# A change to a kernel

A Trainium2 kernel in raw Bass. Each change is traced through the code before it is run; then its result is given, and at the end why.

## The inputs

From the reference program:

~~~python
D_MODEL = 2048
BATCH = 1
SEQ = 256
DEPTH = 2
DEC_BATCH = 1
DEC_SEQ = 64
PAST_LEN = 128
CHUNK = 64
N_META = 16
ROPE_THETA = 10000.0
EPS = 1e-6
Q_BLOCK = 128
N_AB = (DEPTH + 1) // 2
N_CD = DEPTH // 2
A_HEADS = 8
A_KV_HEADS = 2
A_HEAD_DIM = D_MODEL // 2 // A_HEADS
IDX_HEADS = 16
IDX_DIM = 64
TOPK_MAX = 256
B_HEADS = 8
B_Q_RANK = D_MODEL // 4
B_KV_RANK = D_MODEL // 8
B_NOPE = 128
B_ROPE = 64
B_V = D_MODEL // 2 // B_HEADS
C_WIDTH = D_MODEL // 2
C_BLOCKS = 8
C_BLOCK = C_WIDTH // C_BLOCKS
CONV_W = 4
RG_C = 8.0
D_HEADS = 4
D_KDIM = D_MODEL // 2 // D_HEADS
D_VDIM = 256
D_FF = 4 * D_MODEL
AB_SPLITS = [A_HEADS * A_HEAD_DIM, A_KV_HEADS * A_HEAD_DIM, A_KV_HEADS * A_HEAD_DIM,
             IDX_HEADS * IDX_DIM, IDX_DIM, IDX_HEADS, B_Q_RANK, B_KV_RANK, B_ROPE]
AB_IN = sum(AB_SPLITS)
AB_OUT = A_HEADS * A_HEAD_DIM + B_HEADS * B_V
CD_SPLITS = [C_WIDTH, C_WIDTH, D_HEADS * D_KDIM, D_HEADS * D_KDIM, D_HEADS * D_VDIM, D_HEADS * D_VDIM]
~~~

The reference program's inputs, by name, type and shape:

~~~text
x_prompt: float32 [1, 256, 2048]
x_sample: float32 [1, 64, 2048]
cache_a_k: float32 [1, 1, 128, 2, 128]
cache_a_v: float32 [1, 1, 128, 2, 128]
cache_a_kidx: float32 [1, 1, 128, 64]
cache_b_latent: float32 [1, 1, 128, 256]
cache_b_krope: float32 [1, 1, 128, 64]
state_c_conv: float32 [1, 1, 3, 1024]
state_c_h: float32 [1, 1, 1024]
state_d_s: float32 [1, 1, 4, 256, 256]
meta_tokens: float32 [16, 2048]
norm_mix: float32 [2, 2048]
norm_mlp: float32 [2, 2048]
ab_w_in: float32 [1, 2048, 3472]
ab_w_out: float32 [1, 2048, 2048]
a_q_norm: float32 [1, 128]
a_k_norm: float32 [1, 128]
b_q_lat_norm: float32 [1, 512]
b_w_uq: float32 [1, 512, 1536]
b_kv_lat_norm: float32 [1, 256]
b_w_ukv: float32 [1, 256, 2048]
b_qn_norm: float32 [1, 128]
b_qr_norm: float32 [1, 64]
b_kn_norm: float32 [1, 128]
b_kr_norm: float32 [1, 64]
cd_w_in: float32 [1, 2048, 6144]
cd_w_out: float32 [1, 2048, 2048]
c_conv_w: float32 [1, 4, 1024]
c_conv_b: float32 [1, 1024]
c_gate_a_w: float32 [1, 8, 128, 128]
c_gate_a_b: float32 [1, 1024]
c_gate_x_w: float32 [1, 8, 128, 128]
c_gate_x_b: float32 [1, 1024]
c_lambda: float32 [1, 1024]
d_out_norm: float32 [1, 256]
mlp_w_up: float32 [2, 2048, 8192]
mlp_w_down: float32 [2, 8192, 2048]
~~~

## The kernel

This version passes the check below. Parts that the changes do not touch are left out, as marked.

~~~python
from contextlib import ExitStack
import numpy as np
import concourse.bass as bass
from concourse import mybir
F32 = mybir.dt.float32
F32R = mybir.dt.float32r
ACT = mybir.ActivationFunctionType
ALU = mybir.AluOpType
P = 128
D = 2048
KT = D // P
NS_TOK, NMETA, SEQ = 64, 16, 256
TP = NMETA + SEQ
T = NS_TOK + TP
PAST = 128
KEYS = PAST + T
CHUNK = 64
EPS = 1e-6
UNIT = 1024
CU = 8
NR = 4
U_ABIN, N_ABIN = 0, 7
U_UQ = U_ABIN + CU * N_ABIN
U_KN = U_UQ + 6
U_V = U_KN + 2
U_ABOUT = U_V + 2
U_MLP0 = U_ABOUT + 4 * CU
U_CDIN, N_CDIN = U_MLP0 + 32 * CU, 12
GATE_CHUNKS, GATE_AT = (2, 3, 4, 5), 6
U_CDOUT = U_CDIN + N_CDIN * CU + len(GATE_CHUNKS)
U_MLP1 = U_CDOUT + 4 * CU
N_UNITS = U_MLP1 + 32 * CU
G_ABIN = 0
G_ABOUT = G_ABIN + N_ABIN
G_MLP0 = G_ABOUT + 4
G_CDIN = G_MLP0 + 32
G_CDOUT = G_CDIN + N_CDIN
G_MLP1 = G_CDOUT + 4
G_END = G_MLP1 + 32
KA, KK, WI, QI, CKV, VA, CQ, QA = 0, 2, 3, 4, 12, 14, 16, 20
CX, CG, DK, DQ, DV, DG = 0, 8, 16, 24, 32, 40
def cd_chunk(c):
    return U_CDIN + CU * c + sum(g < c for g in GATE_CHUNKS), CU + (c in GATE_CHUNKS)
QT = [(0, 0, 208), (80, 128, 336), (208, 128, 464)]
SEG = [0, 208, 416, 752]
QN = [(0, 80), (80, 208), (208, 336)]
KTILE = [(0, 128), (128, 208), (208, 336), (336, 464)]
TT = [(0, 80), (80, 208), (208, 336)]
SAMPLE = slice(NMETA, NMETA + NS_TOK)
I0, O0 = (NMETA, 80, 208), (0, 320, 576)
NPT = 704
TOPK_S, TOPK_P = (PAST + NS_TOK) // 4, SEQ // 4
NEG, TAKEN = -1e30, -3e38
GAIN = {}
# ... lines 55 to 61 left out
NGAIN = _n
GAMMA = [1.0 - 2.0 ** (-5.0 - h) for h in range(4)]
def at(i, per, c):
    if i is None:
        return c
    return i * per + c
class Chain:
    def __init__(self, eng, sem):
        self.eng, self.sem, self.n = eng, sem, 0
    def mark(self, ins):
        ins.then_inc(self.sem, 1)
        self.n += 1
        return self.n
    def need(self, n):
        self.eng.wait_ge(self.sem, n)
    def link(self, ins):
        self.need(self.mark(ins))
def build(nc, x_in, wstream, gains_in, cst_in, tabs_in, adm_in, ret_in, decq_in,
# ... lines 80 to 82 left out
    with ctx:
        def sem(name):
            return ctx.enter_context(nc.semaphore(name))
        base, end = 16512, 229344
        cur = [base]
        def keep(name, shape, dt=F32):
            t = nc.alloc_sbuf_tensor_at(name, shape, dt, offset=cur[0])
            cur[0] += int(np.prod(shape[1:])) * 4
            cur[0] = (cur[0] + 31) // 32 * 32
            return t
        def place(name, shape, offset, dt=F32):
            size = int(np.prod(shape[1:])) * 4
            assert offset % 32 == 0 and offset + size <= end, (name, offset, size, end)
            return nc.alloc_sbuf_tensor_at(name, shape, dt, offset=offset)
        TB = T * 4
        x = keep("x", [P, KT, T])
        stage = keep("stage", [P, NR, UNIT])
        w_hi = keep("w_hi", [P, NR, UNIT], F32R)
        w_lo = keep("w_lo", [P, NR, UNIT], F32R)
# ... lines 102 to 115 left out
        ident, ones = cst[:, 0, :], cst[:, 1, :]
        decq = place("decq", [P, 4, NS_TOK], tab_at + 2 * TB)
        A = cur[0]
        warm = place("warm", [P, 512], A + 30 * TB, F32R)
        xh = place("xh", [P, KT, T], A, F32R)
        xl = place("xl", [P, KT, T], A + KT * TB, F32R)
# ... lines 122 to 131 left out
        B = A + 2 * KT * TB
        zt = place("zt", [P, 28, T], B)
# ... lines 134 to 136 left out
        C = B + 28 * TB
# ... lines 138 to 142 left out
        W = C3 + 2 * KEYS * 4
# ... lines 144 to 152 left out
        ptb = place("ptb", [P, 2, 3, P], W + 9 * 1024 + 4096)
        V = W + 9 * 1024 + 4096 + 3072
        kA = place("kA", [P, 2, KEYS], V)
        kk = place("kk", [P, KEYS], V + 2 * KEYS * 4)
        vA = place("vA", [P, 4, 256], V + 3 * KEYS * 4)
        biasA = place("biasA", [P, SEG[3]], V + 3 * KEYS * 4 + 4096)
        sdm = place("sdm", [P, 2, T], V + 3 * KEYS * 4 + 4096 + SEG[3] * 4)
        vB = place("vB", [P, 4, 1024], V)
        pairrow = place("pairrow", [P, 4, P], V + 16384)
        hh = place("hh", [P, 16, T], B, F32R)
        hl = place("hl", [P, 16, T], B + 16 * TB, F32R)
        mt1 = place("mt1", [P, 4, T], B + 32 * TB)
        mt2 = place("mt2", [P, 4, T], B + 36 * TB)
        ssq = place("ssq", [P, 4, T], W)
        sst = place("sst", [P, 4, T], W + 4 * TB)
        z2 = place("z2", [P, 48, T], B)
        xs = place("xs", [P, KT, NS_TOK], B + DG * TB)
        t1 = place("t1", [P, 8, T], B + DG * TB)
        C1 = B + 48 * TB
# ... lines 172 to 192 left out
        PS = ctx.enter_context(nc.psum_tensor("PS", [P, 8, 512], F32))
        def gcol(name, i=0, rows=slice(0, P)):
            c = GAIN[name] + i
            return gains[rows, c:c + 1]
        stage_full = [sem(f"stage_full{i}") for i in range(NR)]
        hi_ready = sem("hi_ready")
        lo_ready = sem("lo_ready")
        unit_done = sem("unit_done")
        evac = sem("evac")
        w_first, hi_first, lo_first, warm_zero, xsq_ready = (
            [sem("w_first0"), sem("w_first1")], sem("hi_first"), sem("lo_first"), sem("warm_zero"), sem("xsq_ready"))
        const_in = sem("const_in")
        x_in_s, gains_in_s = [sem(f"x_in_s{i}") for i in range(10)], sem("gains_in_s")
        x_moved, y_outs = sem("x_moved"), sem("y_outs")
        past_in = sem("past_in")
        pad_zero = sem("pad_zero")
        xh_ready, xl_ready = sem("xh_ready"), sem("xl_ready")
        ssq_ready, ssum_done, rms_ready = sem("ssq_ready"), sem("ssum_done"), sem("rms_ready")
        dchain, pchain = sem("dchain"), sem("pchain")
        hh_ready, hl_ready, hsq_done = sem("hh_ready"), sem("hl_ready"), sem("hsq_done")
        latsq, latms, latsd, lat_ready, lath_ready, latl_ready = (
            sem("latsq"), sem("latms"), sem("latsd"), sem("lat_ready"), sem("lath_ready"),
            sem("latl_ready"))
        va_psum, tok_copied = sem("va_psum"), sem("tok_copied")
        k_sq, k_ms, k_psum, k_sd, k_rinv, k_turned = (sem("k_sq"), sem("k_ms"), sem("k_psum"), sem("k_sd"),
                                                      sem("k_rinv"), sem("k_turned"))
        qi_turned = sem("qi_turned")
        qa_sq, qa_ms, qa_sd, qa_rinv, qa_bc, qa_turned = (
            sem("qa_sq"), sem("qa_ms"), sem("qa_sd"), sem("qa_rinv"), sem("qa_bc"), sem("qa_turned"))
        qb_sq, qb_ms, qb_sd, qb_rinv, qb_bc, qb_turned = (
            sem("qb_sq"), sem("qb_ms"), sem("qb_sd"), sem("qb_rinv"), sem("qb_bc"), sem("qb_turned"))
        kn_raw, kn_sq, kn_ms, kn_sd, kn_rinv, kn_bc, kn_turned = (
            sem("kn_raw"), sem("kn_sq"), sem("kn_ms"), sem("kn_sd"), sem("kn_rinv"), sem("kn_bc"), sem("kn_turned"))
        kpad_ready, pair_ready = sem("kpad_ready"), sem("pair_ready")
        idx_psum, relu_ready, idx_added, bias_ready = (sem("idx_psum"), sem("relu_ready"),
                                                       sem("idx_added"), sem("bias_ready"))
        qkv_evac = sem("qkv_evac")
        sc_psum, smax, p_ready, pn_ready = sem("sc_psum"), sem("smax"), sem("p_ready"), sem("pn_ready")
        pt_psum, pta_ready, ptb_ready = sem("pt_psum"), sem("pta_ready"), sem("ptb_ready")
        o_psum, moh_ready, mol_ready = sem("o_psum"), sem("moh_ready"), sem("mol_ready")
        out_s = sem("out_s")
        tab2_in, cx_in, cx_copied, conv_outs = sem("tab2_in"), sem("cx_in"), sem("cx_copied"), sem("conv_outs")
        clast_ready, exp_ready, tanh_ready, asq_ready, w_ready = (
# ... lines 236 to 257 left out
        def halves(k):
            cs = (ALL, LIVE)[k // 2]
            t0 = (DK, DQ)[k // 2] + 4 * (k % 2)
            v = z2[:, t0:t0 + 4, :].rearrange("p (h e) t -> p h e t", e=2)
            cosb, sinb = (tab[:, i, cs].unsqueeze(1).to_broadcast([P, 2, cs.stop - cs.start]) for i in range(2))
            return v[:, :, 0, cs], v[:, :, 1, cs], cosb, sinb, rr[:, :, :, cs]
        X_FINAL = [0, G_MLP0, G_CDIN, G_MLP1]
        NORM_G = [G_ABIN, G_MLP0, G_CDIN, G_MLP1]
        X_PIECES = [(t, t + 1) for t in range(4)] + [(t, t + 2) for t in range(4, KT, 2)]
        ALL, LIVE = slice(0, T), slice(NMETA, T)
        COLS = [ALL, ALL, ALL, LIVE]
        MOVES = ((slice(0, NS_TOK), SAMPLE), (slice(NS_TOK, NS_TOK + NMETA), slice(0, NMETA)),
                 (slice(NMETA + NS_TOK, T),) * 2)
        CD_COLS = [ALL, ALL, LIVE, LIVE, ALL, ALL, LIVE, LIVE, ALL, ALL, LIVE, LIVE]
        def SB(n):
            return 4 * (1 - NORM_G[n] % 2) + 3
        IDX_AT = [(3, 4), (3, 5), (3, 6)] + [(4, k) for k in range(1, 6)]
        @block.sync
        def _(sp):
            def x_piece(i):
                a, b = X_PIECES[i]
                sp.dma_start(x[:, a:b], x_in[:, a:b]).then_inc(x_in_s[i], 16)
            for u in range(2):
                sp.dma_start(stage[:, u, 0:512], wstream[u, :, 0:512]).then_inc(w_first[u], 16)
                x_piece(2 * u)
                sp.dma_start(stage[:, u, 512:UNIT], wstream[u, :, 512:UNIT]).then_inc(stage_full[u], 16)
                x_piece(2 * u + 1)
            for u in range(2, CU):
                if u >= NR:
                    sp.wait_ge(lo_ready, u - NR + 1)
                sp.dma_start(stage[:, u % NR, :], wstream[u]).then_inc(stage_full[u % NR], 16)
                x_piece(u + 2)
            sp.dma_start(cst[:], cst_in).then_inc(const_in, 16)
            sp.wait_ge(lo_ready, CU - NR + 1)
            sp.dma_start(stage[:, 0, :], wstream[CU]).then_inc(stage_full[0], 16)
            sp.dma_start(tab[:], tabs_in[:, 0:4, :]).then_inc(const_in, 16)
            for s in range(1, NR):
                sp.wait_ge(lo_ready, CU + s + 1 - NR)
                sp.dma_start(stage[:, s, :], wstream[CU + s]).then_inc(stage_full[s], 16)
            with sp.Fori(CU // NR + 1, N_UNITS // NR) as i:
                for s in range(NR):
                    sp.wait_ge(lo_ready, i * NR + (s + 1 - NR))
                    sp.dma_start(stage[:, s, :], wstream[i * NR + s]).then_inc(stage_full[s], 16)
            for u in range(N_UNITS // NR * NR, N_UNITS):
                sp.wait_ge(lo_ready, u - NR + 1)
                sp.dma_start(stage[:, u % NR, :], wstream[u]).then_inc(stage_full[u % NR], 16)
        @block.scalar
        def _(act):
            def split(u, i=None, per=0):
                s = u % NR
                act.wait_ge(stage_full[s], at(i, 16 * per // NR, 16 * (u // NR + 1)))
                if u >= NR:
                    act.wait_ge(unit_done, at(i, per, u - NR + 1))
                act.activation(w_hi[:, s, :], stage[:, s, :], ACT.Copy).then_inc(hi_ready, 1)
            def step(u0, i=None, per=0, last=False, hook=None, each=None):
                for k in range(NR, CU + (0 if last else NR)):
                    split(u0 + k, i, per)
                    if hook and k == NR + 5:
                        hook()
                    if each:
                        each(k)
            def norm_tiles(n, t0, t1):
                for t in range(t0, t1):
                    for src, dst in MOVES if n == 2 else ((COLS[n],) * 2,):
                        e = act.activation(xh[:, t, dst], x[:, t, src], ACT.Copy, scale=gcol("norm", 16 * n + t))
                    e.then_inc(xh_ready, 1)
            def norm_ahead(n):
                def f(k):
                    if k == NR:
                        act.wait_ge(evac, X_FINAL[n] - 1)
                    if k < NR + 6:
                        norm_tiles(n, 2 * (k - NR), 2 * (k - NR) + 2)
                return f
            def norm_rest(n):
                act.wait_ge(evac, X_FINAL[n])
                norm_tiles(n, 12, KT)
            def rms(n):
                def f():
                    act.wait_ge(ssum_done, n + 1)
                    act.activation(rstd[:, COLS[n]], PS[:, SB(n), COLS[n]], ACT.Sqrt, scale=1.0 / D,
                                   bias=gcol("eps")).then_inc(rms_ready, 1)
                return f
# ... lines 340 to 362 left out
            def mlp(n, u_mlp, g_mlp, L, whole, ahead=None):
                cs = COLS[n]
                def body(f):
                    for c in range(4):
                        step(u_mlp + CU * c, f, 64, hook=rms(n) if whole and c == 0 else None)
                        g = 16 * L + c
                        act.wait_ge(evac, at(f, 8, g_mlp + c + 1))
                        if not (whole and c == 0 and L == 0):
                            act.wait_ge(hl_ready, at(f, 4, g))
                        act.activation(mt2[:, :, cs], mt1[:, :, cs], ACT.Square).then_inc(hsq_done, 1)
                        act.wait_ge(hsq_done, at(f, 4, g + 1))
                        act.activation(hh[:, 4 * c:4 * c + 4, cs], mt2[:, :, cs], ACT.Copy).then_inc(hh_ready, 1)
                    for c in range(4):
                        step(u_mlp + 32 + CU * c, f, 64, each=ahead if c == 3 else None)
                return body
            def mlp_last(u_mlp, g_mlp, L):
                f = 3
                cs = LIVE
                for c in range(4):
                    step(u_mlp + 64 * f + CU * c)
                    g = 16 * L + 4 * f + c
                    act.wait_ge(evac, g_mlp + 8 * f + c + 1)
                    act.wait_ge(hl_ready, g)
                    act.activation(mt2[:, :, cs], mt1[:, :, cs], ACT.Square).then_inc(hsq_done, 1)
                    act.wait_ge(hsq_done, g + 1)
                    act.activation(hh[:, 4 * c:4 * c + 4, cs], mt2[:, :, cs], ACT.Copy).then_inc(hh_ready, 1)
                for c in range(4):
                    step(u_mlp + 64 * f + 32 + CU * c, last=c == 3)
                    if c:
                        act.wait_ge(evac, G_END - 4 + c)
                        act.dma_start(y_out[:, 4 * c - 4:4 * c], x[:, 4 * c - 4:4 * c]).then_inc(y_outs, 16)
            act.dma_start(gains[:], gains_in).then_inc(gains_in_s, 16)
            def x_piece(i):
                act.wait_ge(x_in_s[i], 16)
                norm_tiles(0, *X_PIECES[i])
            def squares(g):
                act.activation(xsq[:, 4 * g:4 * g + 4, :], x[:, 4 * g:4 * g + 4, :], ACT.Square).then_inc(xsq_ready, 1)
# ... lines 400 to 411 left out
            def start_piece(j):
                if 4 <= j < 8:
                    x_piece(j + 2)
                    squares(j - 4)
            def softplus_input():
                lam = gains[:, GAIN["lam"]:GAIN["lam"] + 8]
                act.activation(spt[:, 0, :], lam, ACT.Abs).then_inc(sp_abs, 1)
                act.wait_ge(sp_abs, 1)
                act.activation(spt[:, 1, :], spt[:, 0, :], ACT.Exp, scale=-1.0).then_inc(sp_exp, 1)
# ... lines 421 to 532 left out
            def gate_piece(c, j):
# ... lines 534 to 584 left out
                if c == 11 and j == 8:
                    act.wait_ge(outc_ready, 1)
                    act.activation(moh[:, 0:8, LIVE], z2[:, CG:CG + 8, LIVE], ACT.Copy).then_inc(doh_ready, 1)
                if c == 11 and j == 10:
                    act.wait_ge(rope2_d, 8)
# ... lines 590 to 611 left out
            act.wait_ge(evac, G_CDIN + 12)
            act.activation(sgd[:, 0:4, LIVE], z2[:, DG:DG + 4, LIVE], ACT.Sigmoid).then_inc(silu_sig, 1)
            for h in range(4):
                act.wait_ge(st_psum, 2 * h + 1)
# ... lines 616 to 619 left out
                act.wait_ge(do_psum, h + 1)
                act.activation(osq[:, :, LIVE], PS[:, 1:3, LIVE], ACT.Square).then_inc(osq_ready, 1)
                if h < 3:
                    tokens_first(h + 1)
# ... lines 624 to 626 left out
                if h == 0:
                    act.activation(sgd[:, 4:8, LIVE], z2[:, DG + 4:DG + 8, LIVE], ACT.Sigmoid).then_inc(silu_sig, 1)
                act.wait_ge(od_ready, h + 1)
                act.activation(moh[:, 8 + 2 * h:10 + 2 * h, LIVE], z2[:, DG + 2 * h:DG + 2 * h + 2, LIVE],
                               ACT.Copy).then_inc(doh_ready, 1)
            for c in range(4):
                step(U_CDOUT + CU * c, each=norm_ahead(3) if c == 3 else None)
            norm_rest(3)
            mlp(3, U_MLP1, G_MLP1, 1, True)(0)
            with act.Fori(1, 3) as f:
                mlp(3, U_MLP1, G_MLP1, 1, False)(f)
            mlp_last(U_MLP1, G_MLP1, 1)
            act.wait_ge(evac, G_END)
            act.dma_start(y_out[:, 12:KT], x[:, 12:KT]).then_inc(y_outs, 16)
            act.wait_ge(y_outs, 64)
        @block.vector
        def _(dve):
            ch = Chain(dve, dchain)
            def split(u, i=None, per=0):
                s = u % NR
                dve.wait_ge(hi_ready, at(i, per, u + 1))
                dve.tensor_tensor(w_lo[:, s, :], stage[:, s, :], w_hi[:, s, :].bitcast(F32),
                                  ALU.subtract).then_inc(lo_ready, 1)
            def step(u0, take, i=None, per=0, last=False, each=None):
                for k in range(NR, CU + (0 if last else NR)):
                    if k == CU + NR - 1:
                        take()
                    split(u0 + k, i, per)
                    if each:
                        each(k)
                if last:
                    take()
            def norm_tiles(n, t0, t1):
                for t in range(t0, t1):
                    dve.wait_ge(xh_ready, 16 * n + t + 1)
                    for src, dst in MOVES if n == 2 else ((COLS[n],) * 2,):
                        e = dve.scalar_tensor_tensor(xl[:, t, dst], x[:, t, src], gcol("norm", 16 * n + t),
                                                     xh[:, t, dst].bitcast(F32), ALU.mult, ALU.subtract)
                    e.then_inc(xl_ready, 1)
            def norm_ahead(n):
                def f(k):
                    if k < NR + 6:
                        norm_tiles(n, 2 * (k - NR), 2 * (k - NR) + 2)
                return f
            def norm_rest(n):
                dve.wait_ge(evac, X_FINAL[n])
                norm_tiles(n, 12, KT)
            def rms(n):
                dve.wait_ge(rms_ready, n + 1)
                ch.link(dve.reciprocal(rstd[:, COLS[n]], rstd[:, COLS[n]]))
            rstd4 = rstd[:].unsqueeze(1).to_broadcast([P, 4, T])
            def banks(g, cs=ALL):
                b = 4 * (g % 2)
                return PS[:, b:b + 4, cs]
            def take_scaled(u0, g, dst, i=None, su=0, sg=0):
                dve.wait_ge(unit_done, at(i, su, u0 + CU))
                dve.tensor_tensor(dst, banks(g), rstd4, ALU.mult).then_inc(evac, 1)
            def take_added(u0, g, c, cs, i=None, su=0):
                dve.wait_ge(unit_done, at(i, su, u0 + CU))
                dst = x[:, 4 * c:4 * c + 4, cs]
                dve.tensor_tensor(dst, banks(g, cs), dst, ALU.add).then_inc(evac, 1)
            z24 = z2[:].rearrange("p (c m) t -> p c m t", m=4)
            def attend(g0, h0, bias, scale, sb):
                pb, ob = 4 - sb, 6 - sb
                for s in range(8 + 3):
# ... lines 692 to 722 left out
                    if s >= 3:
                        g = g0 + s - 3
                        dve.wait_ge(moh_ready, g + 1)
                        dve.tensor_tensor(mol[:, h0 + s - 3, :], PS[:, ob + g % 2, 0:T],
                                          moh[:, h0 + s - 3, :].bitcast(F32),
                                          ALU.subtract).then_inc(mol_ready, 1)
            def take_up(u0, g, c, f, whole, L, cs):
                dve.wait_ge(unit_done, at(f, 64, u0 + CU))
                if not (whole and c == 0 and L == 0):
                    dve.wait_ge(hh_ready, at(f, 4, 16 * L + c))
                dve.scalar_tensor_tensor(mt1[:, :, cs], banks(g, cs), 0.0,
                                         rstd[:, cs].unsqueeze(1).to_broadcast([P, 4, cs.stop - cs.start]),
                                         ALU.max, ALU.mult).then_inc(evac, 1)
            def low_h(c, f, L, cs):
                dve.wait_ge(hh_ready, at(f, 4, 16 * L + c + 1))
                dve.tensor_tensor(hl[:, 4 * c:4 * c + 4, cs], mt2[:, :, cs], hh[:, 4 * c:4 * c + 4, cs].bitcast(F32),
                                  ALU.subtract).then_inc(hl_ready, 1)
            def mlp(n, u_mlp, g_mlp, L, whole, last=False, ahead=None):
                cs = COLS[n]
                def body(f):
                    for c in range(4):
                        def take():
                            if whole and c == 0:
                                rms(n)
                            take_up(u_mlp + CU * c, g_mlp + c, c, f, whole, L, cs)
                        step(u_mlp + CU * c, take, f, 64)
                        low_h(c, f, L, cs)
                    for c in range(4):
                        step(u_mlp + 32 + CU * c,
                             lambda: take_added(u_mlp + 32 + CU * c, g_mlp + c, c, cs, f, 64), f, 64,
                             last=last and c == 3, each=ahead if c == 3 else None)
                return body
            dve.memset(warm[:].bitcast(F32), 0.0).then_inc(warm_zero, 1)
            for u in range(2):
                dve.wait_ge(hi_first, u + 1)
                dve.tensor_tensor(w_lo[:, u, 0:512], stage[:, u, 0:512], w_hi[:, u, 0:512].bitcast(F32),
                                  ALU.subtract).then_inc(lo_first, 1)
                if u == 0:
                    dve.wait_ge(gains_in_s, 16)
                norm_tiles(0, 2 * u, 2 * u + 1)
                dve.wait_ge(hi_ready, u + 1)
                dve.tensor_tensor(w_lo[:, u, 512:UNIT], stage[:, u, 512:UNIT], w_hi[:, u, 512:UNIT].bitcast(F32),
                                  ALU.subtract).then_inc(lo_ready, 1)
                norm_tiles(0, 2 * u + 1, 2 * u + 2)
            for u in range(2, NR):
                split(u)
                norm_tiles(0, 2 * u, 2 * u + 2)
            def start_sum(j):
                if 6 <= j < 9:
                    dve.wait_ge(xsq_ready, j - 4)
                    n = 4 * (j - 5)
                    ch.link(dve.tensor_tensor(xsq[:, 0:4], xsq[:, 0:4], xsq[:, n:n + 4], ALU.add))
                if j == 8:
                    ch.link(dve.tensor_tensor(xsq[:, 0:2], xsq[:, 0:2], xsq[:, 2:4], ALU.add))
                    dve.tensor_tensor(ssq[:, 0], xsq[:, 0], xsq[:, 1], ALU.add).then_inc(ssq_ready, 1)
            def softplus():
                u_, z_, z2_ = spt[:, 1, :], spt[:, 2, :], spt[:, 3, :]
# ... lines 780 to 794 left out
            def tabb(k, n):
                return tab[:, k, :].unsqueeze(1).to_broadcast([P, n, T])
            def half_sines(out, q, k, side, gain=None):
                a, b = (slice(0, 64), slice(64, P)) if side == 0 else (slice(64, P), slice(0, 64))
                n = q.shape[1]
                tb = tab[a, k + 1, :].unsqueeze(1).to_broadcast([64, n, T])
                if gain is None:
                    return ch.mark(dve.tensor_tensor(out[b], q[a], tb, ALU.mult))
                return ch.mark(dve.scalar_tensor_tensor(out[b], q[a], gcol(gain, rows=a), tb, ALU.mult, ALU.mult))
            def ab_piece(g, j):
# ... lines 805 to 835 left out
                if g in (2, 3):
# ... lines 837 to 845 left out
                    if j == 7:
                        ch.need(ch.n)
                        dve.tensor_tensor(q4, q4, rb4[:], ALU.add).then_inc(qi_turned, 1)
                for n, (gc, k) in enumerate(IDX_AT):
                    if (g, j) == (gc, k + 5):
# ... lines 851 to 919 left out
                def take():
                    if g == 0:
                        rms(0)
                    take_scaled(U_ABIN + CU * g, g, zt4[:, g])
# ... lines 924 to 971 left out
            def state_queries(h):
                if h >= 2:
                    dve.wait_ge(do_psum, h - 1)
                q8 = z2[:, DQ + 2 * h:DQ + 2 * h + 2, SAMPLE]
                dve.tensor_tensor(qd[:, h % 2], q8, decq[:, h, :].unsqueeze(1).to_broadcast([P, 2, NS_TOK]),
                                  ALU.mult).then_inc(qd_ready, 1)
            norm_rest(2)
            parts = ((0, NS_TOK, 0), (NS_TOK, T, 3))
            def gate_piece(c, j):
# ... lines 981 to 1007 left out
                if 0 <= g < 4:
# ... lines 1009 to 1011 left out
                    if j == 9:
# ... lines 1013 to 1016 left out
                        for n in range(2):
                            for a, b, h0 in ((0, NS_TOK, gcol("h0", 2 * g + n)), (NS_TOK, T, 0.0)):
                                dve.tensor_tensor_scan(z2[:, CX + 2 * g + n, a:b], av[:, n, a:b], tv[:, n, a:b],
                                                       h0, ALU.mult, ALU.add).then_inc(scan_done, 1)
                if 7 <= c <= 10:
                    k = c - 7
# ... lines 1023 to 1031 left out
                    if j == 9:
                        dve.wait_ge(rope2_d, 2 * k + 1)
                        dve.wait_ge(rope2_p, 2 * k + 1)
                        dve.tensor_tensor(x1, rr_[:, 0], rr_[:, 1], ALU.subtract).then_inc(rope2_d, 1)
                    if j == 10:
                        dve.wait_ge(rope2_d, 2 * k + 2)
            for c in range(N_CDIN):
                u0, n = cd_chunk(c)
                for j in range(NR, n + NR):
                    if j == n + NR - 1:
                        if c == 0:
                            rms(2)
                        if c == 10:
                            dve.wait_ge(outc_ready, 1)
                        dve.wait_ge(unit_done, u0 + n)
                        cs = CD_COLS[c]
                        dve.tensor_tensor(z24[:, c, :, cs], banks(G_CDIN + c, cs), rstd4[:, :, cs],
# ... lines 1049 to 1051 left out
                    if c == 11 and j == 9:
                        dve.wait_ge(doh_ready, 1)
                        dve.tensor_tensor(mol[:, 0:8, LIVE], z2[:, CG:CG + 8, LIVE],
                                          moh[:, 0:8, LIVE].bitcast(F32), ALU.subtract).then_inc(dol_ready, 1)
                    if c == 11 and j == 10:
                        dve.wait_ge(dol_ready, 1)
                        state_queries(0)
            def decayed_scores(h):
                dve.wait_ge(ds_psum, h + 1)
                dve.wait_ge(mask_in[h % 2], 16 * (h // 2 + 1))
                dve.tensor_tensor(pT[0:80, h % 2, 0:320], PS[0:80, 3, 0:320], dmask[0:80, h % 2, 0:320],
                                  ALU.mult)
                dve.tensor_tensor(pT[:, h % 2, 320:NPT], PS[:, 4, 0:384], dmask[:, h % 2, 320:NPT],
                                  ALU.mult).then_inc(pT_ready, 1)
            dve.wait_ge(s0_in_s, 16)
            decayed_scores(0)
            for h in range(4):
# ... lines 1069 to 1071 left out
                dve.scalar_tensor_tensor(so[:, h % 2], s0[:, :, h, :], float(np.float32(GAMMA[h] ** NS_TOK)),
                                         PS[:, 0, :].rearrange("p (a b) -> p a b", a=2),
                                         ALU.mult, ALU.add).then_inc(st_sample, 1)
                if h < 3:
                    state_queries(h + 1)
# ... lines 1077 to 1085 left out
                dg = z2[:, DG + 2 * h:DG + 2 * h + 2, LIVE]
                dve.tensor_tensor(dg, dg, osq[:, :, LIVE], ALU.mult).then_inc(od_ready, 1)
                dve.wait_ge(doh_ready, h + 2)
                dve.wait_ge(od_ready, h + 1)
                dve.tensor_tensor(mol[:, 8 + 2 * h:10 + 2 * h, LIVE], dg,
                                  moh[:, 8 + 2 * h:10 + 2 * h, LIVE].bitcast(F32),
                                  ALU.subtract).then_inc(dol_ready, 1)
            dve.wait_ge(x_moved, 1)
            for c in range(4):
                step(U_CDOUT + CU * c, lambda: take_added(U_CDOUT + CU * c, G_CDOUT + c, c, LIVE),
                     each=norm_ahead(3) if c == 3 else None)
            norm_rest(3)
            mlp(3, U_MLP1, G_MLP1, 1, True)(0)
            with dve.Fori(1, 3) as f:
                mlp(3, U_MLP1, G_MLP1, 1, False)(f)
            mlp(3, U_MLP1, G_MLP1, 1, False, last=True)(3)
        @block.tensor
        def _(pe):
            def product(u, j, kt, rh, rl, first, last, bank0, m=4, cols=ALL):
                s = u % NR
                for o in range(m):
                    c = 512 * j + P * o
                    wh, wl = w_hi[:, s, c:c + P], w_lo[:, s, c:c + P]
                    out = PS[:, bank0 + o, cols]
                    pe.matmul(out, wh, rh, start=first, stop=False)
                    pe.matmul(out, wh, rl, start=False, stop=False)
                    mm = pe.matmul(out, wl, rh, start=False, stop=last)
                return mm
            def chunk(u0, g, xh, xl, i=None, su=0, sg=0, need=None, hook=None, cs=ALL, ks=range(CU)):
                if g >= 2 or i is not None:
                    pe.wait_ge(evac, at(i, sg, g - 1))
                for k in ks:
                    if need:
                        need(k)
                    pe.wait_ge(lo_ready, at(i, su, u0 + k + 1))
                    for j in range(2):
                        kt = 2 * k + j
                        mm = product(u0 + k, j, kt, xh[:, kt, cs], xl[:, kt, cs], kt == 0, kt == KT - 1,
                                     4 * (g % 2), cols=cs)
                    mm.then_inc(unit_done, 1)
                    if hook:
                        hook(k)
            def need_x(n):
                return lambda k: pe.wait_ge(xl_ready, 16 * n + 2 * k + 2)
            def sum_squares(n):
                def f(k=5):
                    if k != 5:
                        return
                    pe.wait_ge(ssq_ready, n + 1)
                    pe.wait_ge(evac, NORM_G[n])
                    pe.matmul(PS[:, SB(n), COLS[n]], ones, ssq[:, 2 if n == 2 else 0, COLS[n]], start=True,
                              stop=True).then_inc(ssum_done, 1)
                return f
            def attend(g0, scores, values, sb, tail):
                pb, ob = 4 - sb, 6 - sb
                for s in range(8 + 3):
# ... lines 1142 to 1185 left out
            def sel(kind, j, n=8):
                c = GAIN[kind] + 15 - j
                return gains[:, c:c + n]
            def spread(out, j, rows, n=8):
                return pe.matmul(out, ident[0:n, j:j + 1].to_broadcast([n, P]), rows, start=True, stop=True)
            def ab_side(g):
                def hook(k):
                    bank = 4 * (1 - g % 2)
                    if (g, k) == (1, 2):
                        pe.wait_ge(evac, 1)
                        pe.wait_ge(k_sq, 1)
                        for j, kind in enumerate(("sel128", "sel128", "sel64")):
                            mm = pe.matmul(PS[0:8, 0, 0:T], sel(kind, j), sq4[:, j, :], start=j == 0,
                                           stop=j == 2)
                        mm.then_inc(k_ms, 1)
                    if (g, k) == (1, 5):
                        pe.wait_ge(k_rinv, 1)
                        for j in range(3):
                            spread(PS[:, 1 + j, 0:T], j, sdr[0:8])
                        for q, (t0, _, _) in enumerate(QT):
                            mm = pe.transpose(PS[:, 0, 16 * q:16 * q + 16], zt[0:16, WI, t0:t0 + P],
                                              ident[0:16, 0:16])
                        mm.then_inc(k_psum, 1)
                    if (g, k) in IDX_AT:
                        n = IDX_AT.index((g, k))
                        if n == 0:
                            pe.wait_ge(qi_turned, 2)
                            pe.wait_ge(kpad_ready, 1)
                        if n == 3:
                            pe.wait_ge(evac, 4)
                        elif n:
# ... lines 1217 to 1256 left out
            for g in range(N_ABIN):
# ... lines 1258 to 1267 left out
                if g == 0:
# ... lines 1269 to 1271 left out
                    for u in range(2):
                        for j in range(2):
                            if j == 0:
                                pe.wait_ge(lo_first, u + 1)
                            else:
                                pe.wait_ge(lo_ready, u + 1)
                            kt = 2 * u + j
                            pe.wait_ge(xl_ready, kt + 1)
                            mm = product(u, j, kt, xh[:, kt, :], xl[:, kt, :], kt == 0, False, 0)
                        mm.then_inc(unit_done, 1)
# ... lines 1282 to 1313 left out
            def scores_a(h, out, t0, k0, k1):
                return pe.matmul(out, zt[:, QA + h, t0:t0 + P], kA[:, h // 4, k0:k1], start=True, stop=True)
            def keys_b(c):
                u = U_KN + c
                pe.wait_ge(lo_ready, u + 1)
                if c:
                    pe.wait_ge(kn_raw, c)
                else:
                    pe.wait_ge(latl_ready, 2)
                    pe.wait_ge(smax, 8)
                for j in range(2):
                    mm = product(u, j, j, lath[:, j, :], latl[:, j, :], j == 0, j == 1, 0, cols=slice(0, KEYS))
                mm.then_inc(unit_done, 1)
# ... lines 1327 to 1341 left out
            def values_b(c):
                u = U_V + c
                s = u % NR
                pe.wait_ge(lo_ready, u + 1)
                for k, (a, b) in enumerate(KTILE):
                    out = PS[0:b - a, k, :]
                    for j in range(2):
                        wh, wl = w_hi[:, s, 512 * j:512 * j + 512], w_lo[:, s, 512 * j:512 * j + 512]
                        pe.matmul(out, lath[:, j, a:b], wh, start=j == 0, stop=False)
                        pe.matmul(out, latl[:, j, a:b], wh, start=False, stop=False)
                        mm = pe.matmul(out, lath[:, j, a:b], wl, start=False, stop=j == 1)
                mm.then_inc(unit_done, 1)
# ... lines 1354 to 1375 left out
            def need_heads(k):
                if k == 0:
                    pe.wait_ge(smax, 16)
                    pe.wait_ge(mol_ready, 8)
                if k >= 4:
                    pe.wait_ge(mol_ready, 2 * k + 2)
            def scores_b(h, out, t0, k0, k1):
                pe.wait_ge(kn_turned, 1 + h // 4)
                pe.matmul(out, qb[:, h, t0:t0 + P], kn[:, h, k0:k1], start=True, stop=False)
                return pe.matmul(out, qb[:, 8 + h // 2, t0:t0 + P], kpad[:, 2 + h % 2, k0:k1], start=False,
                                 stop=True)
# ... lines 1387 to 1391 left out
            def mlp(n, u_mlp, g_mlp, L, whole):
                def body(f):
                    for c in range(4):
                        if whole and c == 1:
                            pe.wait_ge(rms_ready, n + 1)
                        chunk(u_mlp + CU * c, g_mlp + c, xh, xl, f, 64, 8,
                              need=need_x(n) if whole and c == 0 else None,
                              hook=sum_squares(n) if whole and c == 0 else None, cs=COLS[n])
                    for c in range(4):
                        chunk(u_mlp + 32 + CU * c, g_mlp + 4 + c, hh, hl, f, 64, 8, cs=COLS[n],
                              need=(lambda k: pe.wait_ge(hl_ready, at(f, 4, 16 * L + k // 2 + 1)))
                              if c == 0 else None)
                return body
# ... lines 1405 to 1458 left out
            def decayed_scores(h, parts=(1, 2, 0)):
                if h:
                    pe.wait_ge(pT_ready, h)
                for j in parts:
                    bank, o, i0 = ((3, 0, I0[0]), (4, 0, I0[1]), (4, 256, I0[2]))[j]
                    a, b = TT[j]
                    for d in range(2):
                        mm = pe.matmul(PS[0:b - a, bank, o:o + T - i0], z2[:, DK + 2 * h + d, a:b],
                                       z2[:, DQ + 2 * h + d, i0:T], start=d == 0, stop=d == 1)
                if 0 in parts:
                    mm.then_inc(ds_psum, 1)
            def prompt_state(h):
                pe.wait_ge(ktok_ready, h + 1)
                for d in range(2):
                    out = PS[:, 5, 256 * d:256 * d + 256]
                    pe.matmul(out, ktok[0:80, h % 2, 0, P * d:P * d + P], vtok[0:80, h % 2, 0, :],
                              start=True, stop=False)
                    for k in (1, 2):
                        mm = pe.matmul(out, ktok[:, h % 2, k, P * d:P * d + P], vtok[:, h % 2, k, :],
                                       start=False, stop=k == 2)
                mm.then_inc(st_psum, 1)
            def sample_state(h):
                if h:
                    pe.wait_ge(osd_ready, h)
                for d in range(2):
                    mm = pe.matmul(PS[:, 0, 256 * d:256 * d + 256], ksam[0:80, P * d:P * d + P],
                                   vtok[0:80, h % 2, 0, :], start=True, stop=True)
                mm.then_inc(st_psum, 1)
# ... lines 1487 to 1506 left out
            def output_squares(h):
                pe.wait_ge(osq_ready, h + 1)
                pe.wait_ge(st_sample, h + 1)
                for e in range(2):
                    mm = pe.matmul(PS[:, 0, LIVE], ones, osq[:, e, LIVE], start=e == 0, stop=e == 1)
                mm.then_inc(oms_psum, 1)
# ... lines 1513 to 1526 left out
            pe.wait_ge(st_prompt, 4)
            chunk(U_CDOUT, G_CDOUT, moh, mol, need=lambda k: pe.wait_ge(dol_ready, max(1, k - 2)),
                  hook=lambda k: output_squares(3) if k == 0 else None, cs=LIVE)
            pe.wait_ge(od_ready, 4)
            pe.wait_ge(st_sample, 4)
            chunk(U_CDOUT + CU, G_CDOUT + 1, moh, mol, cs=LIVE)
            with pe.Fori(1, 2) as i:
                for c in range(2):
                    chunk(U_CDOUT + CU * c, G_CDOUT + c, moh, mol, i, 2 * CU, 2, cs=LIVE)
            for f in range(4):
                mlp(3, U_MLP1, G_MLP1, 1, f == 0)(f)
        @block.gpsimd
        def _(pool):
            ch = Chain(pool, pchain)
            def sum_squares(n):
                cs = COLS[n]
                for g in range(4):
                    pool.wait_ge(evac, X_FINAL[n] - 3 + g)
                    xg = x[:, 4 * g:4 * g + 4, cs]
                    if g == 0:
                        ch.link(pool.tensor_tensor(ssq[:, :, cs], xg, xg, ALU.mult))
# ... lines 1548 to 1554 left out
                for src, dst in MOVES if n == 2 else ((cs, cs),):
                    e = pool.tensor_tensor(ssq[:, 2 if n == 2 else 0, dst], ssq[:, 0, src], ssq[:, 1, src], ALU.add)
                e.then_inc(ssq_ready, 1)
            outs = [0]
            def send(dst, src):
                pool.dma_start(dst, src).then_inc(out_s, 16)
                outs[0] += 16
            pool.memset(kpad[:], 0.0).then_inc(pad_zero, 1)
            pool.wait_ge(const_in, 32)
            for j in range(4):
                pair = ident[0:16, 8 + 2 * j:10 + 2 * j].unsqueeze(1).unsqueeze(3).to_broadcast([16, 2, 2, 32])
                e = pool.tensor_copy(pairrow[0:16, j].rearrange("p (r e f) -> p r e f", r=2, e=2), pair)
            e.then_inc(pair_ready, 1)
            pool.wait_ge(k_turned, 2)
            pool.wait_ge(pad_zero, 1)
            pool.wait_ge(past_in, 80)
            for slot, (src, dst) in enumerate(((0, 0), (0, 32), (32, 0), (32, 32))):
                for half in (0, 64):
                    e = pool.tensor_copy(kpad[dst + half:dst + half + 32, slot, :],
# ... lines 1574 to 1602 left out
            def gate_input(g):
                pool.wait_ge(gate_ready, 4 * g + 4)
                pool.tensor_tensor(ig[:], ig[:], xc[:], ALU.mult).then_inc(igx_ready, 1)
# ... lines 1606 to 1629 left out
            for k in range(4):
# ... lines 1631 to 1637 left out
                pool.wait_ge(rope2_d, 2 * k + 1)
                pool.tensor_tensor(x2, rr_[:, 2], rr_[:, 3], ALU.add).then_inc(rope2_p, 1)
            pool.wait_ge(rope2_p, 8)
            pool.wait_ge(dol_ready, 1)
# ... lines 1642 to 1661 left out
def send_state(pool, h, so, s_out, st_sample, st_prompt, st_out):
    pool.wait_ge(st_sample, h + 1)
    pool.dma_start(s_out[:, 0, h], so[:, h % 2]).then_inc(st_out[h % 2], 16)
    pool.wait_ge(st_prompt, h + 1)
    pool.dma_start(s_out[:, 1, h], so[:, 2 + h % 2]).then_inc(st_out[h % 2], 16)
def constants():
    pos = np.concatenate([PAST + np.arange(NS_TOK), np.arange(TP)]).astype(np.float32)
    order = np.r_[NS_TOK:NS_TOK + NMETA, 0:NS_TOK, NS_TOK + NMETA:T]
    def angles(dim):
        inv = (np.float32(10000.0) ** (-np.arange(0, dim, 2, dtype=np.float32) / np.float32(dim))).astype(np.float32)
        return (inv[:, None] * pos[None, :]).astype(np.float32).astype(np.float64)
    tabs = np.zeros((P, 6, T), np.float32)
    a = np.tile(angles(128), (2, 1))
    tabs[:, 0], tabs[:, 1] = np.cos(a), np.sin(a)
    a = np.tile(angles(64), (4, 1))
# ... lines 1677 to 1689 left out
    for q, (t0, k0, k1) in enumerate(QT):
# ... lines 1691 to 1715 left out
def kernel(**inputs):
# ... lines 1717 to 1722 left out
    def cols(v):
        return v.reshape(-1, P).T
    def pair_rows(v):
        return np_.concatenate([v[:32], v[:32], v[32:], v[32:]])[:, None]
# ... lines 1727 to 1746 left out
    def units(m):
        k, n = m.shape
        return m.reshape(k // 256, 2, P, n // 512, 512).transpose(3, 0, 2, 1, 4).reshape(-1, P, UNIT)
    w = a["cd_w_in"][0]
    cd_w = np_.concatenate([w[:, 0:2048], w[:, 3072:4096], w[:, 2048:3072], w[:, 4096:]], 1)
    def mlp_units(i):
        up, down = a["mlp_w_up"][i], a["mlp_w_down"][i]
        return [x_ for f in range(4) for x_ in (units(up[:, D * f:D * f + D]), units(down[D * f:D * f + D]))]
# ... lines 1755 to 1800 left out
    for name, v in ins:
        v = np_.ascontiguousarray(v)
        arrays[f"in_{name}"] = v
        args.append(nc.dram_tensor(f"in_{name}", v.shape, mybir.dt.from_np(v.dtype), kind="ExternalInput").ap())
    for name, shape in outs:
        args.append(nc.dram_tensor(f"out_{name}", shape, F32, kind="ExternalOutput").ap())
# ... lines 1807 to 1809 left out
    def rows(v):
        return v.transpose(2, 1, 0).reshape(v.shape[2], -1)
# ... lines 1812 to 1825 left out
~~~

## The check

Each version is built for the chip and then run in the instruction-level simulator with its race detector on. The run must end, and the outputs must be finite and agree with the reference within bounds. A version can fail by a data race, a semaphore race, a deadlock, NaN or inf, wrong values, a read of memory that it has not written, or a refusal by the build. The simulator fills memory that was never written with NaN and refuses most reads of bytes that still belong to an earlier tile.

## Change 1, to the kernel above

~~~diff
--- before.py
+++ after.py
@@ -203,6 +203,7 @@
             [sem("w_first0"), sem("w_first1")], sem("hi_first"), sem("lo_first"), sem("warm_zero"), sem("xsq_ready"))
         const_in = sem("const_in")
         x_in_s, gains_in_s = [sem(f"x_in_s{i}") for i in range(10)], sem("gains_in_s")
+        y_done, y_ready = sem("y_done"), sem("y_ready")
         x_moved, y_outs = sem("x_moved"), sem("y_outs")
         past_in = sem("past_in")
         pad_zero = sem("pad_zero")
@@ -636,15 +637,26 @@
             with act.Fori(1, 3) as f:
                 mlp(3, U_MLP1, G_MLP1, 1, False)(f)
             mlp_last(U_MLP1, G_MLP1, 1)
-            act.wait_ge(evac, G_END)
-            act.dma_start(y_out[:, 12:KT], x[:, 12:KT]).then_inc(y_outs, 16)
-            act.wait_ge(y_outs, 64)
+            for o in range(4):
+                act.wait_ge(y_ready, o + 1)
+                act.dma_start(y_out[:, 12 + o], x[:, 12 + o]).then_inc(y_outs, 16)
+            act.wait_ge(y_outs, 112)
         @block.vector
         def _(dve):
             ch = Chain(dve, dchain)
+            WI0 = P * (WI % 4)
+            def wi_low(u, js, done):
+                kts = stage[:, u % NR, :].rearrange("p (j c) -> p j c", j=2)
+                hi = w_hi[:, u % NR, :].rearrange("p (j c) -> p j c", j=2)
+                dve.tensor_tensor(hi[:, js, WI0 + 32:WI0 + 48], kts[:, js, WI0:WI0 + 16],
+                                  hi[:, js, WI0:WI0 + 16].bitcast(F32), ALU.subtract).then_inc(done, 1)
             def split(u, i=None, per=0):
                 s = u % NR
                 dve.wait_ge(hi_ready, at(i, per, u + 1))
+                if i is None and u < CU:
+                    ch.link(dve.tensor_tensor(w_lo[:, s, :], stage[:, s, :], w_hi[:, s, :].bitcast(F32), ALU.subtract))
+                    wi_low(u, slice(0, 2), lo_ready)
+                    return
                 dve.tensor_tensor(w_lo[:, s, :], stage[:, s, :], w_hi[:, s, :].bitcast(F32),
                                   ALU.subtract).then_inc(lo_ready, 1)
             def step(u0, take, i=None, per=0, last=False, each=None):
@@ -749,20 +761,23 @@
                         low_h(c, f, L, cs)
                     for c in range(4):
                         step(u_mlp + 32 + CU * c,
-                             lambda: take_added(u_mlp + 32 + CU * c, g_mlp + c, c, cs, f, 64), f, 64,
+                             (lambda: None) if last and c == 3 else
+                             (lambda: take_added(u_mlp + 32 + CU * c, g_mlp + c, c, cs, f, 64)), f, 64,
                              last=last and c == 3, each=ahead if c == 3 else None)
                 return body
             dve.memset(warm[:].bitcast(F32), 0.0).then_inc(warm_zero, 1)
             for u in range(2):
                 dve.wait_ge(hi_first, u + 1)
-                dve.tensor_tensor(w_lo[:, u, 0:512], stage[:, u, 0:512], w_hi[:, u, 0:512].bitcast(F32),
-                                  ALU.subtract).then_inc(lo_first, 1)
+                ch.link(dve.tensor_tensor(w_lo[:, u, 0:512], stage[:, u, 0:512], w_hi[:, u, 0:512].bitcast(F32),
+                                          ALU.subtract))
+                wi_low(u, slice(0, 1), lo_first)
                 if u == 0:
                     dve.wait_ge(gains_in_s, 16)
                 norm_tiles(0, 2 * u, 2 * u + 1)
                 dve.wait_ge(hi_ready, u + 1)
-                dve.tensor_tensor(w_lo[:, u, 512:UNIT], stage[:, u, 512:UNIT], w_hi[:, u, 512:UNIT].bitcast(F32),
-                                  ALU.subtract).then_inc(lo_ready, 1)
+                ch.link(dve.tensor_tensor(w_lo[:, u, 512:UNIT], stage[:, u, 512:UNIT],
+                                          w_hi[:, u, 512:UNIT].bitcast(F32), ALU.subtract))
+                wi_low(u, slice(1, 2), lo_ready)
                 norm_tiles(0, 2 * u + 1, 2 * u + 2)
             for u in range(2, NR):
                 split(u)
@@ -1099,6 +1114,10 @@
             with dve.Fori(1, 3) as f:
                 mlp(3, U_MLP1, G_MLP1, 1, False)(f)
             mlp(3, U_MLP1, G_MLP1, 1, False, last=True)(3)
+            for o in range(4):
+                dve.wait_ge(y_done, o + 1)
+                dst = x[:, 12 + o, LIVE]
+                dve.tensor_tensor(dst, PS[:, 4 * ((G_END - 1) % 2) + o, LIVE], dst, ALU.add).then_inc(y_ready, 1)
         @block.tensor
         def _(pe):
             def product(u, j, kt, rh, rl, first, last, bank0, m=4, cols=ALL):
@@ -1108,8 +1127,11 @@
                     wh, wl = w_hi[:, s, c:c + P], w_lo[:, s, c:c + P]
                     out = PS[:, bank0 + o, cols]
                     pe.matmul(out, wh, rh, start=first, stop=False)
-                    pe.matmul(out, wh, rl, start=False, stop=False)
-                    mm = pe.matmul(out, wl, rh, start=False, stop=last)
+                    if u < CU and o == WI % 4:
+                        mm = pe.matmul(out, wh, rl, start=False, stop=last)
+                    else:
+                        pe.matmul(out, wh, rl, start=False, stop=False)
+                        mm = pe.matmul(out, wl, rh, start=False, stop=last)
                 return mm
             def chunk(u0, g, xh, xl, i=None, su=0, sg=0, need=None, hook=None, cs=ALL, ks=range(CU)):
                 if g >= 2 or i is not None:
@@ -1203,8 +1225,9 @@
                         for j in range(3):
                             spread(PS[:, 1 + j, 0:T], j, sdr[0:8])
                         for q, (t0, _, _) in enumerate(QT):
-                            mm = pe.transpose(PS[:, 0, 16 * q:16 * q + 16], zt[0:16, WI, t0:t0 + P],
-                                              ident[0:16, 0:16])
+                            for r in (0, 32):
+                                mm = pe.matmul(PS[:, 0, 16 * q:16 * q + 16], zt[r:r + 16, WI, t0:t0 + P],
+                                               ident[r:r + 16, r:r + 16], start=r == 0, stop=r == 32)
                         mm.then_inc(k_psum, 1)
                     if (g, k) in IDX_AT:
                         n = IDX_AT.index((g, k))
@@ -1533,8 +1556,25 @@
             with pe.Fori(1, 2) as i:
                 for c in range(2):
                     chunk(U_CDOUT + CU * c, G_CDOUT + c, moh, mol, i, 2 * CU, 2, cs=LIVE)
-            for f in range(4):
+            for f in range(3):
                 mlp(3, U_MLP1, G_MLP1, 1, f == 0)(f)
+            u0, g0 = U_MLP1 + 3 * 64, G_MLP1 + 3 * 8
+            for c in range(4):
+                chunk(u0 + CU * c, g0 + c, xh, xl, cs=LIVE)
+            for c in range(3):
+                chunk(u0 + 32 + CU * c, g0 + 4 + c, hh, hl, cs=LIVE,
+                      need=(lambda k: pe.wait_ge(hl_ready, 16 + 12 + k // 2 + 1)) if c == 0 else None)
+            chunk(N_UNITS - CU, G_END - 1, hh, hl, cs=LIVE, ks=range(CU - 2))
+            pe.wait_ge(lo_ready, N_UNITS)
+            for o in range(4):
+                for kt in range(KT - 4, KT):
+                    s, c = (N_UNITS - CU + kt // 2) % NR, 512 * (kt % 2) + P * o
+                    wh, wl = w_hi[:, s, c:c + P], w_lo[:, s, c:c + P]
+                    out = PS[:, 4 * ((G_END - 1) % 2) + o, LIVE]
+                    pe.matmul(out, wh, hh[:, kt, LIVE], start=False, stop=False)
+                    pe.matmul(out, wh, hl[:, kt, LIVE], start=False, stop=False)
+                    mm = pe.matmul(out, wl, hh[:, kt, LIVE], start=False, stop=kt == KT - 1)
+                mm.then_inc(y_done, 1)
         @block.gpsimd
         def _(pool):
             ch = Chain(pool, pchain)
~~~

### Trace

1. Hunks in diff order.
- H1: new semaphores `y_done`, `y_ready`.
- H2 (ACT tail): the one DMA of `x[:, 12:KT]` becomes four, each behind `y_ready`; final wait `y_outs` 112.
- H3 (DVE): `wi_low` writes `w_hi` columns WI0+32..WI0+48 of each 512 half; `split` for `u < CU` signals `lo_ready` from `wi_low`.
- H4 (DVE mlp): the last `take_added` (f=3, c=3) is dropped, with its `unit_done` wait and its `evac` increment.
- H5 (DVE start): units 0 and 1 signal `lo_first` and `lo_ready` from `wi_low`.
- H6 (DVE tail): four adds from PS banks into `x[:, 12+o, LIVE]`, behind `y_done`.
- H7 (PE `product`): for `u < CU`, o=3, the `wl` matmul is dropped.
- H8 (PE hook (1,5)): each transpose becomes two matmuls, r=0 and r=32, into `PS[:, 0, 16q:16q+16]`.
- H9 (PE tail): f=3 unrolled; the last four kt are issued bank by bank, with `y_done`.

2. H3/H5 values. WI=3, so WI0=384; `wi_low` reads columns 384..400 of `stage` and `w_hi`, and writes 416..432, inside the 512 half. With H7, output tile o=3 of group 0 gets rows 0..15 = wh·(xh+xl) and rows 32..47 = lo·(xh+xl). Their sum in H8 is the full product, each row scaled by the same `rstd4` column factor. Columns 416..432 must be unused padding; the AB weight layout in `kernel` is left out. The other printed reader of this tile in the old code was `zt[0:16, WI, ...]` only.

3. H3/H5 ordering. Does `wi_low` overwrite `w_hi` while the full subtract still reads it? `ch.link(...)` marks and waits on `dchain` before `wi_low` issues, so no. Does PE read before the write? It waits `lo_first, u + 1` or `lo_ready, u + 1`, now raised by `wi_low`, one increment per place as before: counts unchanged. At u=0 the first `wi_low` writes columns 416..432, half 0, while ACT's second-half copy is signalled by `hi_ready`; the ACT lines for these halves are left out, and the DVE reads of 512:UNIT sit behind `hi_ready, u + 1`. Slot reuse: ACT's `split` of unit 4 waits `unit_done` 1, after PE's use, which follows `lo_ready` 1; SP's refill waits `lo_ready`, which follows the last `stage` read. For u=4..7, `i is None` and `u < CU` hold; u=8..11 take the old path. The output is the F32R `w_hi` view in SBUF, written by DVE like `w_lo`, at 4-byte offsets.

4. H7 reach. Could `u < CU` catch another unit? `keys_b` uses U_KN = 56+6 = 62; every later chunk has u0 ≥ 8. Only units 0..7 change. `mm` is still the last matmul issued (o=3), and the Trainium skill, "TensorE: Matmul & The Clock Gate", states that matmuls start and end in program order, so `unit_done` on it covers the unit. `stop=last` stays on the group's final matmul.

5. H8 shapes. r=0: lhsT `zt[0:16, WI, t0:t0+128]` (K=16, M=128), rhs `ident[0:16, 0:16]` (N=16), out [128,16]. r=32: both operands start at partition 32, a legal row position. t0 = 0, 80, 208; 208+128 = 336 = T, in bounds. Rows 32..47 of `zt[:, WI]` are written by `take_scaled` for g=0 over all 128 partitions, and `pe.wait_ge(evac, 1)` at hook (1,2) precedes. Accumulation: q=0 start clears bank 0's bits, r=32 adds; q=1 start clears the bits again but q=0's group is closed and its data stay. The sums are right if the two writes are serialized.

6. H8 concurrency. Are the two writes to the same PSUM bytes ordered? The sequence is: (q0, r=0), (q0, r=32), (q1, r=0), (q1, r=32), (q2, r=0), (q2, r=32), with no semaphore between them; only the last carries `mm.then_inc(k_psum, 1)`. K=16 at partition 0 is row tile (0,0); K=16 at partition 32 is row tile (32,0). The same TensorE page states that small-K operands sliced at partitions 32i land in distinct row groups and run concurrently, a few ns apart; program order of start and end does not keep them from overlapping. All six write bank 0, partitions 0..127, all four quadrants. The Trainium skill, "PSUM — Partial Sum Buffer", states that different row tiles cannot access one bank at the same time, that software must synchronize them, and that two such writes of at least 4 fp32 columns raised the collision error; these have 16. The old transposes all read from partition 0, one row tile. The `spread` calls use rows 0..7 and banks 1..3. So the pair at q=0 is a bank conflict between two row tiles with nothing between them, on every schedule, in group 1, early in the run.

7. H9 counts. PE calls for c=0..3: g0+c waits `evac ≥ g-1`, equal to `at(3, 8, g_mlp + c - 1)`; `lo_ready ≥ u0+k+1` equals `at(3, 64, ...)`. `hl_ready`: old 3·4+16+k//2+1 = 28+k//2+1, the new constant matches. G values: G_ABOUT 7, G_MLP0 11, G_CDIN 43, G_CDOUT 55, G_MLP1 59, G_END 91. Last chunk g=90, banks 4·(90%2) = 0..3; old g passed was 59+7=66, also even. It waits `evac ≥ 89`, which DVE gives at c=1 of the down half; it reaches 90 at c=2 and stops there. `ks=range(6)` covers kt 0..11 with start at kt 0. The tail covers kt 12..15, units N−2 (kt 12,13) and N−1 (kt 14,15), behind `lo_ready, N_UNITS`.

8. Missing `unit_done` for the last two units: who waits on them? ACT's last `split` is unit N−1 and waits `unit_done ≥ N−4`; PE reaches N−2. The DVE wait at N went with H4. DVE's c=2 step splits up to unit N−5 and its `take` waits N−8; the c=3 step splits N−4..N−1. No cycle arises. ACT's `mlp_last` waits `evac ≥ 87+c`, at most 90, met; `evac, G_END` is removed. Pool's printed waits use X_FINAL ≤ 59.

9. H6/H2. DVE reads bank o after `y_done ≥ o+1`, while PE writes bank o+1: different banks. `x[:, 12+o]` was last written by the f=2 `take_added`, ordered through `evac` into PE and back via `y_done`; ACT's earlier DMAs read tiles 0..11 only. `y_outs`: 3 DMAs in `mlp_last` plus 4 = 7·16 = 112, the full count. Each `y_ready` and `y_done` has a single producer engine in order.

10. Weighing. The semaphore counts close in steps 3, 7, 8 and 9, and the arithmetic closes in steps 2 and 5, subject to the unprinted padding. Step 6 stays open: two row tiles write the same PSUM bank back to back without a wait, certain on every schedule and met in group 1, before any value is compared. The forecast is a data race in the form of a PSUM bank conflict.

Verdict before the run: it fails with a data race (chance of passing: 30 in 100).

### Result

The version failed with a data race.

~~~text
PsumBankConflict: PSUM bank conflict (core 0): PE WRITE(PS) and the earlier PE WRITE(PS) both use PSUM bank 0, partitions 0-31, and nothing orders them: the earlier instruction is PE instruction #338 and engine PE is only synchronized with PE instructions through #286. PSUM collision: two Tensor Engine matmuls from different row tiles (stationary operands at SBUF partitions 0 and 32, tiling mode 32x128) write the same PSUM bank quadrant (partitions 0-127 and 0-127) without ordering. The PE array runs different row tiles of one tiling mode concurrently; on trn2 this is NRT error 1004 (PSUM_COLLISION) at 4 or more fp32 columns per matmul and silently wrong sums at 1-2 columns.
Prior Instruction I-6319 :  PE Matmult out=[dt.float32@PS_set:[[4096, 128], [1, 16]]] in=[dt.float32@cst_53_set:[[256, 16], [1, 16]], dt.float32@zt_80_set+1008:[[9408, 16], [1, 128]]] start_tensor_calc=True stop_tensor_calc=False tile_size=(32, 128) tile_position=(0, 0) 
Current Instruction I-6320 :  PE Matmult out=[dt.float32@PS_set:[[4096, 128], [1, 16]]] in=[dt.float32@cst_53_set+8224:[[256, 16], [1, 16]], dt.float32@zt_80_set+302064:[[9408, 16], [1, 128]]] start_tensor_calc=False stop_tensor_calc=True tile_size=(32, 128) tile_position=(32, 0) 
~~~

## Trying a fix

Step 6 found it: I-6319 and I-6320 are its q=0 pair, stationary operands at partitions 0 and 32, tile positions (0, 0) and (32, 0), bank 0. Taking partitions 0 to 47 in both matmuls gives them one row tile, and the column window of `ident` selects the rows.

~~~diff
--- before.py
+++ after.py
@@ -1227,6 +1227,6 @@
                         for q, (t0, _, _) in enumerate(QT):
                             for r in (0, 32):
-                                mm = pe.matmul(PS[:, 0, 16 * q:16 * q + 16], zt[r:r + 16, WI, t0:t0 + P],
-                                               ident[r:r + 16, r:r + 16], start=r == 0, stop=r == 32)
+                                mm = pe.matmul(PS[:, 0, 16 * q:16 * q + 16], zt[0:48, WI, t0:t0 + P],
+                                               ident[0:48, r:r + 16], start=r == 0, stop=r == 32)
                         mm.then_inc(k_psum, 1)
                     if (g, k) in IDX_AT:
~~~

Both matmuls now start at partition 0 with the same height, so queue order suffices for their accumulation. `ident[0:48, r:r + 16]` keeps only rows r to r+15; the other rows of `zt` are finite after `take_scaled` and are multiplied by zero. No count or space changes. The remaining risks are a left-out writer of rows 16 to 47, the unprinted weight padding, and a fault in the new tail that the early stop hid. Chance of passing: 84 in 100.

The patched version passed the check.

The pass confirms that queue order suffices once both matmuls of each q start at partition 0, and that no fault in the new tail was hidden; the patched version was not run on a chip. The patch cures the fault, adds no wait and gives up only the concurrency of the two row tiles. The forecast's left-out writer and weight padding stay unread, but neither spoiled this run.

## Why change 1 failed

The rule is in the message and in the Trainium skill, "PSUM — Partial Sum Buffer": different row tiles run concurrently, and software must keep them out of one bank at the same time. The old transposes all read from partition 0, so they shared one row tile and queue order was enough.

A chip would be harmed too: the skill page reports error 1004 at four or more fp32 columns, and these write 16 (not run on a chip).

The trace in hindsight. Step 6 decided it: it placed the two operands in row tiles (0,0) and (32,0) and found no wait between them, which the message confirms. Step 2 rested on the left-out AB weight layout (columns 416..432 as padding) and step 3 on left-out ACT lines for the first halves. The patched version differs only in the operands of this matmul pair, so its pass bears out, in the simulator, both of those assumptions and the counts of steps 7 to 9 (`y_outs` 7·16 = 112, `G_END` 91).

To carry over. When two matmuls of one tiling mode, such as the halves of a split transpose here, take small-K operands that start at different multiples of 32 partitions, check whether they write the same PSUM bank and quadrant: program order on TensorE does not separate row tiles, so they then need a wait or an explicit drain between them, separate banks or quadrants, or operands that start at one partition, as matmuls that each span both row ranges do here.
